# A change to a kernel

A Trainium2 kernel in raw Bass. Each change is traced through the code before it is run; then its result is given, and at the end why.

## The inputs

From the reference program:

~~~python
D_MODEL = 1024
BATCH = 1
SEQ = 512
DEPTH = 1
GRID_W = 64
CTX_LEN = 256
N_MIX_GROUPS = 4
D_GROUP = D_MODEL // N_MIX_GROUPS
D_MIX = N_MIX_GROUPS * D_GROUP
A_HEADS = 4
A_QK = 32
A_V = D_GROUP // A_HEADS
Q_BLOCK = 128
ROPE_BASE = 10000.0
B_HEADS = 4
B_DIM = D_GROUP // B_HEADS
WIN_R = 8
WIN_C = 16
POOL_SIZES = (2, 4, 8, 16)
POOL_CH = D_GROUP // len(POOL_SIZES)
HY_CH = D_GROUP
HY_ORDER = 2
HY_SHORT = 3
HY_BANDS = 16
HY_EMB = 1 + 2 * HY_BANDS
HY_HIDDEN = 64
HY_SIN_FREQ = 1.0
HY_MIN_DECAY = math.log(1e-2) / 1.5
HY_MAX_DECAY = math.log(1e-2) / 0.3
D_IN = 2 * A_HEADS * 2 * A_QK + A_HEADS * A_V + 3 * B_HEADS * B_DIM + D_GROUP + (HY_ORDER + 1) * HY_CH
N_EXPERTS = 16
N_EXPERT_GROUPS = 4
TOPK_GROUPS = 1
TOP_K = 2
D_EXPERT = 512
EPS = 1e-6
F32 = jnp.float32
ATTN_HEADS = 8
KV_HEADS = 2
Q_PER_KV = ATTN_HEADS // KV_HEADS
HEAD_DIM = 64
D_ATTN = ATTN_HEADS * HEAD_DIM
D_KV = KV_HEADS * HEAD_DIM
WINDOW = 128
BLOCK = 128
NUM_BUCKETS = 32
D_SSM = 512
def setup_inputs(seed=0):
    out = dict(first_inputs(seed))
    for name, value in second_inputs(seed + 1).items():
        if name != "x":
            out[name + "_2"] = value
    return out
def setup_inputs(seed=0):
    import zlib
    import numpy as np
    out = dict(_drawn_inputs(seed))
    spreads = {}
    factors = {'a_lambda': 8.0,
     'b_rpb': 8.0,
     'norm_gain_2': 8.0,
     'b_gate_2': 8.0,
     'attn_sink_2': 8.0,
     'rel_bias_table_2': 3.624,
     'ssm_a_re_2': 64.0,
     'ssm_a_im_2': 47.6,
     'ssm_log_dt_2': 49.744,
     'ssm_b_re_2': 64.0,
     'ssm_b_im_2': 64.0,
     'ssm_c_re_2': 64.0,
     'ssm_c_im_2': 64.0,
     'b_glu_2': 39.57}
    for name, (base, spread) in spreads.items():
        noise = np.random.default_rng([zlib.crc32(name.encode()), seed]).standard_normal(out[name].shape)
        drawn = base * np.exp(spread * noise) if base else spread * noise
        out[name] = jnp.asarray(drawn.astype(out[name].dtype))
    for name, factor in factors.items():
        out[name] = (out[name] * factor).astype(out[name].dtype)
    return out
~~~

## The kernel

This version passes the check below. Parts that the changes do not touch are left out, as marked.

~~~python
from contextlib import ExitStack
import math
import numpy as np
import concourse.bass as bass
from concourse import mybir
F32 = mybir.dt.float32
F32R = mybir.dt.float32r
ALU = mybir.AluOpType
ACT = mybir.ActivationFunctionType
AX_X = mybir.AxisListType.X
P = 128
D = 1024
KD = D // P
T = 512
C = 256
TC = T + C
QT = T // P
# ... lines 18 to 50 left out
for _name, _n in (("ada_b", 48), ("norm1_g", 8), ("norm2_g", 8), ("final_g", 8), ("c", 8), ("c_ctx", 8),
                  ("pool_scale", 2), ("short_w", 18), ("short_b", 6), ("hy_skip", 4), ("f_b1", 1), ("f_b2", 1),
# ... lines 53 to 63 left out
SLABS = ([("ada", j) for j in range(4)] + [("w_in", j) for j in (3, 4, 0, 1, 2)] + [("ada", j) for j in range(4, 12)]
         + [("w_out", j) for j in range(2)]
# ... lines 66 to 68 left out
def turns(a, n):
    yield from [("s", 0, c) for c in range(2 if a == "a" else 1)]
    for i in range(n + 1):
# ... lines 72 to 86 left out
        if a == "b" and i >= 7 and i % HEADS == 3:
            yield ("ot", i // HEADS - 1)
def unit_of(a, turn):
# ... lines 90 to 94 left out
    if kind == "ot_a":
        return ("a", "ot"), "act"
    if kind == "s" and a == "g":
        turn = turn[0:2]
    return (a, *turn), ("dve" if kind == "o" else "act")
def units_of_block_one():
# ... lines 101 to 106 left out
    u += [(("aq",), "act"), (("ak",), "act"), (("aq_rot",), "dve"), (("ak_rot",), "dve"), (("ak_ctx",), "act")]
    u += [(("av", 0), "act"), (("av", 1), "act"), (("bq",), "act"), (("bk",), "act"), (("bk_ctx",), "act")]
    u += [(("bv", 0), "act"), (("bv", 1), "act")]
    u += [(("u_tr", 0), "act")] + [(("fwd", 0, f), "dve") for f in range(QT)]
# ... lines 111 to 120 stand in the diff
class Units:
    def __init__(self, units):
        self.at, self.released = {}, {}
        self.order = [k for k, _ in units]
# ... lines 125 to 127 left out
        for n, (key, engine) in enumerate(units):
            self.at[key] = n
            count[engine] += 1
            self.released[key] = count[engine]
# ... lines 132 to 141 left out
GQ = GP // Q_SSM
CH = 16
# ... lines 144 to 157 left out
def enumerate_rounds(n):
    i = 0
    for turn in turns("g", n):
# ... lines 161 to 164 left out
        elif turn == ("s", 1, 0):
# ... lines 166 to 172 left out
    for i, turn in enumerate_rounds(n):
# ... lines 174 to 187 left out
def two_blocks(nc, xT_d, ctxT_d, slabs_d, vec_d, row_d, small_d, tab_d, bias_b_d, moe_d, g_bias_d, ssm_B_d,
               ssm_C_d, u_scr, y_scr, token_list, stream_rows, y_rows, out_d):
    U = Units(units_of_block_one() + units_after_moe())
    slab_at = {k: n for n, k in enumerate(SLABS)}
    with ExitStack() as ctx:
# ... lines 193 to 199 left out
        def sem(name):
            return ctx.enter_context(nc.semaphore(name))
        PS = ctx.enter_context(nc.psum_tensor("PS", [P, 2 * PSLOTS, 512], F32))
        xT = sb("xT", [P, KD, T])
# ... lines 204 to 208 left out
        ones = sb("ones", [P, P])
# ... lines 210 to 221 left out
        arena = sb("arena", [P, 26640 + 1056 + 512])
        mixT = hT[:, :, 0:T]
        def region(start, shape):
            n = int(np.prod(shape))
            assert start + n <= arena.shape[1], (start, shape)
            names = "abcd"[:len(shape)]
            flat = arena[:, start:start + n]
            if len(shape) == 1:
                return flat
            return flat.rearrange(f"p ({' '.join(names)}) -> p {' '.join(names)}",
                                  **{c: s for c, s in zip(names, shape)})
        R_FWD, R_INV, R_KS, R_HY, R_QKV = 0, 4096, 8192, 12288, 12288 + 6160
        R_POOL, R_TMP = R_QKV + 8192, R_QKV + 8192 + 1056
        fwd = region(R_FWD, [2, QT, 512])
        inv = region(R_INV, [2, QT, 512])
        filt = region(R_INV, [QT, 2, 2, HY])
        spec = region(R_KS, [QT, 2, 512])
        f_b3 = region(R_HY, [2, 2, HY])
        decay = region(R_HY + 1024, [QT, HY])
        z_emb = region(R_HY + 2048, [512])
        f_w = region(R_HY + 2560, [64 + 64 + 1024])[0:HY_HID]
        f_small = region(R_HY + 3712, [2, T])[0:HY_HID]
        even_odd = region(R_QKV, [2, QT, 2, HY])
        sq = region(R_HY, [KD, TC])
        hy_raw = region(R_HY, [6, T + 2])
        hy_tm = region(R_HY, [QT, HY])
        hy_Y = region(R_HY + 1024, [QT, 2, HY])
        hy_u = region(R_HY + 6 * (T + 2), [6, T])
        rope = region(R_INV, [2, T])
        rot = region(R_INV + 1024, [P])
        raw_qk = region(R_INV + 1152, [4, T])
        rope_t = region(R_INV + 1152 + 2048, [T])
        q_a = region(R_QKV, [2, T])
        k_a = region(R_QKV + 1024, [2, TC])
        v_a = region(R_QKV + 2560, [KT, 256])
        q_b = region(R_QKV + 4096, [2, T])
        k_b = region(R_QKV + 5120, [2, TC])
        v_b = region(R_QKV + 6656, [KT, 256])
        prob = region(R_FWD, [2, 2, TC])
        probT = region(R_FWD + 3072, [TC])
        ada_row = post[0:2].rearrange("p a b -> p (a b)")
        bias_b = region(R_INV, [HEADS, BIAS_ROWS * GRID_W])
        pool_u = region(R_POOL, [2, T + 2 * POOL_PAD])
        pool_s = region(R_KS, [2, 2, T + 2 * POOL_PAD])
        pool_d = region(R_KS + 2112, [2, T])
        pool_w = region(R_KS + 3136, [2, P])
        pool_inv = region(R_HY, [2, T])
# ... lines 269 to 274 stand in the diff
        taken = region(12288, [D])
        taken_T = region(13312, [KD, P])
        moe_gT = region(14336, [DE // P, P])
        moe_g = region(14848, [DE])
        moe_s = region(15360, [DE])
# ... lines 280 to 341 left out
        def rounded(x):
            return bass.AP(twin[x.tensor.name], x.offset, x.ap)
        def as_float(x):
            return rounded(x).bitcast(F32)
        def split_weights(key):
            name, m = key
            if name == "branch":
                n = ("mg", m // 4)
                w = slab(n).rearrange("p (b k c) -> p b k c", b=2, k=4)
                return n, [w[:, c, :, P * (m % 4):P * (m % 4) + P] for c in range(2)]
            n = ("g" if name == "gate" else "out2", m // 2)
            w = slab(n).rearrange("p (k c) -> p k c", k=KD)
# ... lines 354 to 356 left out
        def V(name, lo=0, hi=None):
            a, b = VEC[name]
            return vec[:, a + lo:(b if hi is None else a + hi)]
# ... lines 360 to 363 left out
        s_act_read = sem("s_act_read")
# ... lines 365 to 390 left out
        s_sq = sem("s_sq")
# ... lines 392 to 400 left out
        s_gate = sem("s_gate")
# ... lines 402 to 410 left out
        s_pool_d = sem("s_pool_d")
        s_x1 = sem("s_x1")
# ... lines 413 to 453 left out
        s_x3 = sem("s_x3")
        s_final = sem("s_final")
        s_out = sem("s_out")
        s_uscr = sem("s_uscr")
# ... lines 458 to 463 stand in the diff
        s_m_hi, s_m_lo = sem("s_m_hi"), sem("s_m_lo")
        s_ug = sem("s_ug")
        s_bc = sem("s_bc")
        s_prep = sem("s_prep")
# ... lines 468 to 471 left out
        def bank(key, half):
            return PS[:, 2 * U.slot(key) + half, :]
        def both(key):
            s = U.slot(key)
            return PS[:, 2 * s:2 * s + 2, :].rearrange("p a b -> p (a b)")
        def banks_free(eng, key):
            was = U.before(key)
            if was is not None:
                eng.wait_ge(s_act_read if U.by[was] == "act" else s_dve_read, U.released[was])
        def read(eng, key):
            eng.wait_ge(s_act_read if U.by[key] == "act" else s_dve_read, U.released[key])
        def filled(eng, key):
            eng.wait_ge(s_filled, U.full(key))
        def slab(key):
            n = slab_at[key]
            return ring[:, n % RING, :]
        def slab_here(eng, key):
            n = slab_at[key]
            eng.wait_ge(s_slab[n % RING], 16 * (n // RING + 1))
        last_unit = {**{("ada", j): ("ada", j) for j in range(12)}, ("w_in", 3): ("hy", 0), ("w_in", 4): ("hy", 2), ("w_in", 0): ("ak_ctx",),
                     ("w_in", 1): ("bq",), ("w_in", 2): ("bv", 1), ("w_out", 0): ("wo", 1), ("w_out", 1): ("wo", 3),
# ... lines 493 to 498 left out
        def _(sp):
# ... lines 500 to 513 left out
            sp.dma_start(arena[:, R_HY:R_HY + 1024], row_d[:, ROW["f_b3"][0]:]).then_inc(s_decay_in, 16)
# ... lines 515 to 519 left out
            sp.dma_start(xT[:], xT_d).then_inc(s_x, 16)
# ... lines 521 to 541 left out
            sp.dma_start(pool_w, small_d["pool_w"]).then_inc(s_pool_in, 16)
# ... lines 543 to 573 left out
            for h in range(GQA_HEADS):
# ... lines 575 to 579 left out
                if h % 2:
# ... lines 581 to 584 left out
                    for s in range(STEP):
                        rows = slice(CH * s, CH * s + CH)
# ... lines 587 to 605 left out
        def _(pool):
            nc.gpsimd.memset(ones[:], 1.0).then_inc(s_const, 1)
# ... lines 608 to 624 left out
            for level, half in enumerate((1, 1, 2, 4)):
# ... lines 626 to 636 left out
                rows = slice(64 * half_of, 64 * half_of + 64)
                nc.gpsimd.tensor_tensor(pool_d[rows, group, :], dst[rows, group, POOL_PAD:POOL_PAD + T],
                                        pool_inv[rows, group, :], ALU.mult).then_inc(s_pool, 1)
                n += 1
                pool.wait_ge(s_pool, n)
                nc.gpsimd.tensor_tensor(pool_d[rows, group, :], pool_d[rows, group, :],
                                        pool_u[rows, group, POOL_PAD:POOL_PAD + T], ALU.subtract).then_inc(s_pool_d, 1)
                pool.wait_ge(s_pool_d, level + 1)
# ... lines 645 to 686 left out
            for q in range(Q_SSM):
                pairs = slice(GQ * q, GQ * q + GQ)
# ... lines 689 to 710 left out
                for d in range(2):
# ... lines 712 to 733 left out
                    times(out[1], out[1], tmp, ALU.subtract)
                pool.sem_inc(s_prep, 1)
        @block.scalar
        def _(act):
# ... lines 738 to 743 left out
            nc.scalar.activation(silu_c[:, :, 0], V("c"), ACT.Silu).then_inc(s_silu, 1)
            nc.scalar.activation(silu_c[:, :, 1], V("c_ctx"), ACT.Silu).then_inc(s_silu, 1)
            def ada_copy(j):
# ... lines 747 to 749 left out
                nc.scalar.activation(ada_row, bank(("ada", j), 0)[0:2, :], ACT.Copy).then_inc(s_act_read, 1)
# ... lines 751 to 759 left out
            for t in range(QT):
# ... lines 761 to 763 left out
                nc.scalar.activation(filt[:, t], filt[:, t], ACT.Square).then_inc(s_filt_sq, 1)
            def spectrum(f):
                filled(act, ("spec", f))
                nc.scalar.activation(spec[:, f].rearrange("p a b -> p (a b)"), both(("spec", f)),
                                     ACT.Copy).then_inc(s_act_read, 1)
# ... lines 769 to 771 left out
            for k in range(KD):
                if k % 4 == 0:
                    spectrum(k // 4)
                nc.scalar.activation(sq[:, k, 0:T], xT[:, k], ACT.Square).then_inc(s_sq, 1)
                nc.scalar.activation(sq[:, k, T:TC], hT[:, k, T:TC], ACT.Square).then_inc(s_sq, 1)
# ... lines 777 to 786 left out
            def copy_unit(key, dst, src, scale=1.0):
                filled(act, key)
                nc.scalar.activation(dst, src, ACT.Copy, scale=scale).then_inc(s_act_read, 1)
            def two(key, n=512):
                s = U.slot(key)
# ... lines 792 to 799 left out
            for c in range(6):
                nc.scalar.activation(hy_u[:, c], hy_raw[:, c, 1:T + 1], ACT.Identity, bias=V("short_b", c, c + 1),
                                     scale=V("short_w", 6 + c, 7 + c)).then_inc(s_conv0, 1)
# ... lines 803 to 813 left out
            nc.scalar.activation(lam[:, 2:4], lam[:, 0:2], ACT.Exp).then_inc(s_lam_e, 1)
            def out_tr(a, qt):
                key = (a, "ot", qt)
                filled(act, key)
                first = 0 if a == "a" else 2
# ... lines 819 to 830 stand in the diff
                        act.wait_ge(s_max, j + 1)
                        if i >= 2:
                            filled(act, (a, "t", i - 2))
                        elif a == "b":
                            filled(act, ("a", "t", n - 2 + i))
                        nc.scalar.activation(prob[:, i % 2, c], both(key)[:, 0:TC], ACT.Exp,
                                             bias=stat[:, j % 8, 0:1], scale=A_SCALE if a == "a" else 1.0,
                                             accum_out=stat[:, j % 8, 1:2]).then_inc(s_act_read, 1)
                    elif turn[0] == "t":
# ... lines 840 to 842 left out
                        elif a == "b":
                            filled(act, ("a", "o", n - 1))
                        nc.scalar.activation(probT, both(key)[:, 0:TC], ACT.Copy).then_inc(s_act_read, 1)
                    elif turn[0] == "ada":
                        ada_copy(i)
                    elif turn[0] == "ot_a":
                        filled(act, key)
                        nc.scalar.activation(mixT[:, 0:2], both(key).rearrange("p (a b) -> p a b", a=2),
                                             ACT.Copy).then_inc(s_act_read, 1)
                    elif turn[0] == "ot":
                        out_tr(a, i)
                if a == "a":
# ... lines 855 to 865 stand in the diff
            root(4, rstd[:, 0:T])
            for k in range(KD):
                act.wait_ge(s_hmul, 2 * KD + k + 1)
                nc.scalar.activation(hT[:, k, 0:T], hT[:, k, 0:T], ACT.Identity,
                                     bias=mod[:, 24 + k, 0:1]).then_inc(s_h, 1)
            read(act, ("router",))
            nc.scalar.activation(rt_score, rt_score, ACT.Exp).then_inc(s_exp_r, 1)
            for t in range(QT):
# ... lines 874 to 879 left out
            nc.scalar.activation(taken_flat, PS[:, 2:4, :].rearrange("p a b -> p (a b)"), ACT.Copy).then_inc(s_taken_T, 1)
            with act.Fori(0, tiles) as j:
# ... lines 882 to 884 left out
                nc.scalar.activation(taken_flat, PS[:, 2:4, :].rearrange("p a b -> p (a b)"),
                                     ACT.Copy).then_inc(s_taken_T, 1)
                act.wait_ge(s_moe_y, j + 1)
                act.wait_ge(s_rows, 16 * j + 16)
                nc.scalar.activation(y_tile[:, 0:512], PS[:, 6, :], ACT.Copy).then_inc(s_y_act, 1)
# ... lines 890 to 892 left out
            for j, key in enumerate((("n3",), ("n4",))):
                for k in range(KD):
                    act.wait_ge(s_x2, KD * j + k + 1)
                    nc.scalar.activation(sq[:, k, 0:T], xT[:, k], ACT.Square).then_inc(s_sq, 1)
                root(5 + j, rstd[:, 0:T])
            read(act, ("n4",))
            nc.scalar.activation(ssm_p[:, 9], V("log_dt"), ACT.Exp).then_inc(s_ssm_e, 1)
            act.wait_ge(s_ssm_a, 1)
            nc.scalar.activation(ssm_p[:, 9], ssm_p[:, 0], ACT.Exp).then_inc(s_ssm_e, 1)
            nc.scalar.activation(ssm_p[:, 10], ssm_p[:, 0], ACT.Exp, scale=float(STEP)).then_inc(s_ssm_e, 1)
# ... lines 903 to 909 left out
            nc.scalar.activation(k_g[:, 0], bank(key, 0), ACT.Copy)
            nc.scalar.activation(k_g[0:64, 1], bank(key, 0)[64:128], ACT.Copy)
            nc.scalar.activation(k_g[64:128, 1], bank(key, 0)[0:64], ACT.Copy)
            nc.scalar.activation(v_g.rearrange("p a b -> p (a b)"), bank(key, 1), ACT.Copy).then_inc(s_act_read, 1)
            for j in range(2):
                copy_unit(("u", j), u_T[:, 2 * j:2 * j + 2], two(("u", j)))
            for name, z in (("za", z_a), ("zs", z_s)):
                for j in range(2):
                    filled(act, (name, j))
                    nc.scalar.activation(z[:, 2 * j:2 * j + 2], two((name, j)), ACT.Silu).then_inc(s_act_read, 1)
            n = GQA_HEADS * QT
            def ssm_step(kind, q, j=None):
# ... lines 922 to 924 left out
                elif kind == "kern":
                    filled(act, key)
                    for g2 in range(2):
                        ins = nc.scalar.activation(
                            ssm_K[0:CH].rearrange("p (a b) c -> p a b c", b=2)[:, 2 * j:2 * j + 2, g2],
                            bank(key, g2)[0:CH, 0:2 * LAGS * CH].rearrange("p (a c) -> p a c", a=2), ACT.Copy)
                    ins.then_inc(s_act_read, 1)
                elif kind == "sv":
# ... lines 933 to 935 left out
                    for r in range(2):
                        src = bank(key, r).rearrange("p (a k) -> p a k", k=NCH)
                        nc.scalar.activation(ssm_V[:, r, 0:GQ], src[:, 0:GQ], ACT.Copy)
                        ins = nc.scalar.activation(ssm_V[:, r, GQ:, ::-1], src[:, GQ:], ACT.Copy)
                    ins.then_inc(s_act_read, 1)
                else:
                    filled(act, key)
                    for g2 in range(2):
                        for a_ in range(2):
                            dst = hT[:, 2 * q + a_, T:TC].rearrange("p (b g k) -> p b g k", b=2, g=2)[:, :, g2]
                            src = bank(key, g2)[:, 2 * NCH * a_:2 * NCH * a_ + 2 * NCH].rearrange("p (b k) -> p b k", b=2)
                            ins = nc.scalar.activation(dst, src, ACT.Copy)
                    ins.then_inc(s_act_read, 1)
            for round_, turn in enumerate_rounds(n):
# ... lines 950 to 956 left out
                if turn[0] == "s":
# ... lines 958 to 963 left out
                    nc.scalar.activation(g_prob[:, i % 2, 0:cols], bank(key, 0)[:, 0:cols], ACT.Exp,
                                         bias=stat[:, i % 8, 0:1], accum_out=stat[:, i % 8, 1:2]).then_inc(s_act_read, 1)
                elif turn[0] == "t":
# ... lines 967 to 969 left out
                    nc.scalar.activation(g_probT.rearrange("p a b -> p (a b)")[:, 0:cols], bank(key, 0)[:, 0:cols],
                                         ACT.Copy).then_inc(s_act_read, 1)
            def gate(m):
# ... lines 973 to 979 left out
                ins.then_inc(s_act_read, 1)
            def high(n):
                key, whole = split_weights(SPLIT[n])
                slab_here(act, key)
                for c, w in enumerate(whole):
# ... lines 985 to 989 left out
                    nc.scalar.activation(rounded(w_hi[:, c, 0:w.shape[1]]), w, ACT.Copy).then_inc(s_w_hi, 1)
            filled(act, ("sy", Q_SSM - 1))
            for k in range(KD):
                nc.scalar.activation(rounded(h_hi[:, k]), hT[:, k, 0:T], ACT.Copy).then_inc(s_h_hi, 1)
            high(0)
            high(1)
            for c in range(3):
                nc.scalar.activation(rounded(z_hi[c]), z_a[:, c], ACT.Copy).then_inc(s_z_hi, 1)
# ... lines 998 to 1003 left out
            for j in range(2):
# ... lines 1005 to 1009 left out
                ins.then_inc(s_act_read, 1)
            for c in range(4):
                act.wait_ge(s_ssm_out, c + 1)
                if c == 0:
                    nc.scalar.activation(rounded(z_hi[3]), z_a[:, 3], ACT.Copy).then_inc(s_z_hi, 1)
                nc.scalar.activation(rounded(u_hi[:, c]), u_T[:, c], ACT.Copy).then_inc(s_u_hi, 1)
            def merged_high(m):
                act.wait_ge(s_merged, m + 1)
                nc.scalar.activation(rounded(merged_hi[:, m]), merged[:, m], ACT.Copy).then_inc(s_m_hi, 1)
# ... lines 1019 to 1028 left out
            for k in range(KD):
                act.wait_ge(s_x3, k + 1)
                nc.scalar.activation(sq2[:, k], xT[:, k], ACT.Square).then_inc(s_sq, 1)
            root(7, rstd[:, 0:T])
        @block.vector
        def _(dve):
# ... lines 1035 to 1077 left out
            for t in range(QT):
# ... lines 1079 to 1081 left out
                nc.vector.tensor_tensor(even_odd[:, 1, t], filt[:, t, :, 0], filt[:, t, :, 1],
                                        ALU.subtract).then_inc(s_eo, 1)
# ... lines 1084 to 1139 left out
            def spectrum(o):
                for f in range(QT):
# ... lines 1142 to 1153 left out
                    then(nc.vector.tensor_tensor(hy_Y[:, f, 0], hy_Y[:, f, 0], hy_B[:, 1], ALU.subtract))
                    nc.vector.tensor_tensor(hy_Y[:, f, 1], hy_Y[:, f, 1], hy_B[:, 0], ALU.add).then_inc(s_spec, 1)
            def gated(o):
# ... lines 1157 to 1159 left out
                for c in range(2):
                    u = hy_u[:, 4 + c]
                    then(nc.vector.tensor_scalar(u, u, V("hy_skip", 2 * o + c, 2 * o + c + 1), None, ALU.mult))
# ... lines 1163 to 1170 left out
                    dst = u if o == 0 else mixT[:, 6 + c]
                    nc.vector.tensor_tensor(dst, hy_u[:, 2 * o + c], u, ALU.mult).then_inc(s_gate, 1)
# ... lines 1173 to 1175 left out
            then(nc.vector.tensor_tensor(lam[:, 4:5], lam[:, 3:4], lam[:, 2:3], ALU.subtract))
# ... lines 1177 to 1200 left out
            def output(a, i):
# ... lines 1202 to 1206 left out
                else:
                    dst = post[:, qt % 2, VD * h:VD * h + VD]
                    if h == 0 and qt >= 2:
                        filled(dve, (a, "ot", qt - 2))
# ... lines 1211 to 1221 left out
                nc.vector.tensor_scalar(o_root[:], o_root[:], 1.0 / VD, EPS, ALU.mult, ALU.add).then_inc(s_mean, 1)
            def norm_a():
                inverse(3, o_root[:])
                then(nc.vector.tensor_scalar(o_root[:], o_root[:], 1.0 - LAM_INIT, None, ALU.mult))
# ... lines 1226 to 1231 stand in the diff
                if i + 1 < n:
                    row_max("a", i + 1, 0, 2 * i + 2)
                if i < n:
                    combine(i)
# ... lines 1236 to 1241 left out
            then(nc.vector.scalar_tensor_tensor(out=gain2[:], in0=mod[:, 32:40, 0], scalar=1.0,
                                                in1=V("norm2_g"), op0=ALU.add, op1=ALU.mult))
            mean_a()
            row_max("b", 0, 0, 2 * n)
            for i in range(n + 1):
                if i + 1 < n:
                    row_max("b", i + 1, 0, 2 * n + i + 1)
                if i >= 1:
# ... lines 1250 to 1255 stand in the diff
                for c in range(2):
                    m = 2 * j + c
                    ins = nc.vector.scalar_tensor_tensor(out=xT[:, m], in0=bank(key, c), scalar=mod[:, 16 + m, 0:1],
                                                         in1=xT[:, m], op0=ALU.mult, op1=ALU.add)
# ... lines 1260 to 1267 left out
            for k in range(KD):
                nc.vector.scalar_tensor_tensor(out=hT[:, k, 0:T], in0=xT[:, k], scalar=gain2[:, k:k + 1],
# ... lines 1270 to 1276 left out
            nc.vector.tensor_tensor(rt_score, by_tile, rt_a[:, 0:QT, None].broadcast_to([P, QT, EXPERTS]),
                                    ALU.subtract).then_inc(s_dve_read, 1)
# ... lines 1279 to 1327 left out
            then(nc.vector.tensor_tensor_scan(rk_incl, ones[:, 0:EXPERTS], rk_n, 0.0, ALU.mult, ALU.add))
            then(nc.vector.tensor_tensor(rk_first, rk_incl, rk_n, ALU.subtract))
# ... lines 1330 to 1498 left out
            def g_out(i):
                key = ("g", "o", i)
                h, nb = i // QT, i % QT
                rows = slice(64 * (h % 2), 64 * (h % 2) + 64)
# ... lines 1503 to 1506 left out
                nc.vector.tensor_tensor(dst, bank(key, 0)[rows, 0:P], dst, ALU.mult).then_inc(s_dve_read, 1)
# ... lines 1508 to 1581 left out
            def low(n):
                _, whole = split_weights(SPLIT[n])
                for c, w in enumerate(whole):
                    dve.wait_ge(s_w_hi, 2 * n + c + 1)
                    nc.vector.tensor_tensor(rounded(w), w, as_float(w_hi[:, c, 0:w.shape[1]]), ALU.subtract).then_inc(s_w_lo, 1)
            for k in range(KD):
                dve.wait_ge(s_h_hi, k + 1)
                nc.vector.tensor_tensor(rounded(hT[:, k, 0:T]), hT[:, k, 0:T], as_float(h_hi[:, k]), ALU.subtract).then_inc(s_h_lo, 1)
            low(0)
            low(1)
            def z_low(c):
                dve.wait_ge(s_z_hi, c + 1)
                nc.vector.tensor_tensor(rounded(z_a[:, c]), z_a[:, c], as_float(z_hi[c]), ALU.subtract).then_inc(s_z_lo, 1)
# ... lines 1595 to 1613 left out
            for c in range(4):
                dve.wait_ge(s_u_hi, c + 1)
                nc.vector.tensor_tensor(rounded(u_T[:, c]), u_T[:, c], as_float(u_hi[:, c]), ALU.subtract).then_inc(s_u_lo, 1)
            def merged_low(m):
                dve.wait_ge(s_m_hi, m + 1)
                nc.vector.tensor_tensor(rounded(merged[:, m]), merged[:, m], as_float(merged_hi[:, m]), ALU.subtract).then_inc(s_m_lo, 1)
# ... lines 1620 to 1653 left out
        def _(pe):
            def start_unit(key):
                assert key == U.order[units_done[0]], (key, U.order[units_done[0]])
                units_done[0] += 1
                banks_free(pe, key)
            units_done = [0]
            def products(out, pairs, last=False):
                for n, (lhsT, rhs) in enumerate(pairs):
                    ins = nc.tensor.matmul(out, lhsT, rhs, start=(n == 0), stop=(n == len(pairs) - 1))
                if last:
                    ins.then_inc(s_filled, 1)
                return ins
# ... lines 1666 to 1692 left out
            for t in range(QT):
                key = ("f3", t)
                start_unit(key)
                for o in range(2):
                    products(bank(key, o), [(f_small[:, 1, P * t:P * t + P], f_w[:, 128 + 512 * o:640 + 512 * o])],
                             last=(o == 1))
# ... lines 1699 to 1706 left out
            def spectra(f):
                key = ("spec", f)
                start_unit(key)
                for cs in range(2):
                    products(bank(key, cs), [(fwd[:, cs, t, P * f:P * f + P],
                                              even_odd[:, cs, t].rearrange("p a b -> p (a b)")) for t in range(QT)],
                             last=(cs == 1))
# ... lines 1714 to 1719 left out
            for j in range(4):
                o, c = j // 2, j % 2
                products(bank(key, 0)[:, 2 * j:2 * j + 2],
                         [(filt[:, t, o, d, P * c:P * c + P], ones[:, 0:2]) for t in range(QT) for d in range(2)],
                         last=(j == 3))
            key = ("n1",)
            start_unit(key)
            for k in range(KD):
                pe.wait_ge(s_sq, 2 * k + 2)
# ... lines 1729 to 1733 left out
            def chunk(w, col, ctx_cols, out, last, first_time=False):
# ... lines 1735 to 1748 left out
            def tokens(name, w, col):
                for j in range(2):
# ... lines 1751 to 1753 left out
                    for t in tiles:
                        products(both(key)[:, 256 * (t % 4):256 * (t % 4) + 256],
                                 [(hT[:, k, P * t:P * t + P], w[:, k, col:col + 256]) for k in range(KD)],
                                 last=(t == tiles[-1]))
            def w_in(j):
                slab_here(pe, ("w_in", j))
                return slab(("w_in", j)).rearrange("p (k c) -> p k c", k=KD)
# ... lines 1761 to 1769 left out
            for name, at in (("aq", 0), ("ak", 2)):
# ... lines 1771 to 1775 left out
                for c in range(2):
                    products(bank(key, c), [(rot, raw_qk[:, at + c])], last=(c == 1))
# ... lines 1778 to 1785 left out
            def transform(o):
# ... lines 1787 to 1790 left out
                else:
                    pe.wait_ge(s_gate, 2)
# ... lines 1793 to 1797 left out
                for f in range(QT):
# ... lines 1799 to 1802 left out
                    for cs in range(2):
                        products(bank(key, 0)[:, HY * cs:HY * cs + HY],
                                 [(fwd[:, cs, t, P * f:P * f + P], hy_tm[:, t]) for t in range(QT)], last=(cs == 1))
            def inverse(o):
# ... lines 1807 to 1809 left out
                for c in range(2):
                    products(bank(key, c), [(hy_Y[:, f, cs, P * c:P * c + P], inv[:, cs, f])
                                            for cs in range(2) for f in range(QT)], last=(c == 1))
# ... lines 1813 to 1818 left out
            def scores(a, i, c):
# ... lines 1820 to 1826 left out
                rows = slice(lo, lo + (32 if a == "a" else 64))
                q, k = (q_a, k_a) if a == "a" else (q_b, k_b)
                products(bank(key, 0), [(q[rows, h // 2, P * qt:P * qt + P], k[rows, h // 2, 0:T])])
                products(bank(key, 1)[:, 0:C], [(q[rows, h // 2, P * qt:P * qt + P], k[rows, h // 2, T:TC])],
                         last=True)
            def out_tr(a, qt):
                key = (a, "ot", qt)
                start_unit(key)
                read(pe, ("b", "o", HEADS * qt + HEADS - 1))
                for c in range(2):
# ... lines 1837 to 1842 stand in the diff
                    if turn[0] == "s":
                        scores(a, turn[1], turn[2])
                    elif turn[0] == "t":
                        start_unit(key)
                        if a == "a":
# ... lines 1848 to 1853 left out
                    elif turn[0] == "o":
# ... lines 1855 to 1858 left out
                        products(bank(key, 0)[:, 0:VD],
                                 [(probT[:, P * t:P * t + P], v[:, t, VD * h:VD * h + VD]) for t in range(KT)], last=True)
                    elif turn[0] == "ada":
                        ada(i)
                    elif turn[0] == "ada_tr":
                        ada_tr(i)
                    elif turn[0] == "ot_a":
# ... lines 1866 to 1869 left out
                                ins = nc.tensor.transpose(bank(key, c)[:, P * t:P * t + P],
                                                          o_a[:, t, P * c:P * c + P], ident[:])
                        ins.then_inc(s_filled, 1)
                    else:
# ... lines 1874 to 1895 stand in the diff
                pe.wait_ge(s_sq, 2 * KD + k + 1)
                ins = nc.tensor.matmul(bank(key, 0), ones[:], sq[:, k, 0:T], start=(k == 0), stop=(k == KD - 1))
            ins.then_inc(s_filled, 1)
            key = ("router",)
            start_unit(key)
            pe.wait_ge(s_router_in, 16)
            pe.wait_ge(s_h, 3 * KD)
            for t in range(QT):
                products(bank(key, 0)[:, EXPERTS * t:EXPERTS * t + EXPERTS],
                         [(hT[:, k, P * t:P * t + P], router_w[:, k]) for k in range(KD)], last=(t == QT - 1))
# ... lines 1906 to 1916 left out
            for t in range(QT):
                products(bank(key, 0)[:, EXPERTS * t:EXPERTS * t + EXPERTS],
                         [(ones[:], picked[:, b]) for b in range(t)] + [(rt_tab[:, 0:P], picked[:, t])])
            products(bank(key, 1)[:, 0:EXPERTS], [(ones[:], picked[:, t]) for t in range(QT)], last=True)
# ... lines 1921 to 1933 left out
            with pe.Fori(0, tiles) as j:
                pe.wait_ge(s_taken_T, j + 1)
                pe.wait_ge(s_moe_w[0], 16 * j + 16)
                products(PS[:, 0, :], [(taken_T[:, k], w1[:, k]) for k in range(KD)]).then_inc(s_w1x, 1)
                pe.wait_ge(s_moe_w[1], 16 * j + 16)
                products(PS[:, 1, :], [(taken_T[:, k], w3[:, k]) for k in range(KD)]).then_inc(s_w3x, 1)
# ... lines 1940 to 1947 left out
                for c in range(2):
                    ins = products(PS[:, 6 + c, :], [(moe_gT[:, k], w2[:, k, 512 * c:512 * c + 512]) for k in range(DE // P)])
# ... lines 1950 to 1960 left out
            def square_sums(key, x, first):
                start_unit(key)
                for k in range(KD):
                    pe.wait_ge(s_sq, first + k + 1)
                    ins = nc.tensor.matmul(bank(key, 0), ones[:], x[:, k, 0:T], start=(k == 0), stop=(k == KD - 1))
                ins.then_inc(s_filled, 1)
            square_sums(("n3",), sq, 3 * KD)
            square_sums(("n4",), sq, 4 * KD)
            pe.wait_ge(s_h2, KD)
            def features(key, parts):
                start_unit(key)
                for c, (w, col) in enumerate(parts):
                    products(bank(key, c), [(w[:, k, col:col + P], hT[:, k, 0:T]) for k in range(KD)],
                             last=(c == len(parts) - 1))
            def in2(j):
                slab_here(pe, ("in2", j))
                return slab(("in2", j)).rearrange("p (k c) -> p k c", k=KD)
# ... lines 1978 to 1983 left out
            products(bank(key, 0), [(w[:, k, 0:P], hT[:, k, 0:T]) for k in range(KD)])
            for t in range(QT):
                products(bank(key, 1)[:, P * t:P * t + P],
                         [(hT[:, k, P * t:P * t + P], w[:, k, P:2 * P]) for k in range(KD)], last=(t == QT - 1))
# ... lines 1988 to 2006 left out
            def ssm_kern(q, j):
# ... lines 2008 to 2012 left out
                for g2 in range(2):
                    rows = slice(64 * g2, 64 * g2 + 64)
# ... lines 2015 to 2027 left out
            def ssm_sv(q):
# ... lines 2029 to 2033 left out
                for r in range(2):
                    for dg in range(2 * GQ):
                        for g2 in range(2):
                            rows = slice(64 * g2, 64 * g2 + 64)
# ... lines 2038 to 2040 left out
            def ssm_sy(q):
# ... lines 2042 to 2046 left out
                for g2 in range(2):
                    rows = slice(64 * g2, 64 * g2 + 64)
# ... lines 2049 to 2057 left out
            def g_scores(i):
                key = ("g", "s", i)
                h, nb = i // QT, i % QT
                rows = slice(64 * (h % 2), 64 * (h % 2) + 64)
# ... lines 2062 to 2067 left out
            for round_, turn in enumerate_rounds(n):
# ... lines 2069 to 2085 left out
                else:
                    start_unit(key)
                    read(pe, ("g", "t", i))
                    rows = slice(64 * (h % 2), 64 * (h % 2) + 64)
# ... lines 2090 to 2092 left out
            def split_unit(n):
# ... lines 2094 to 2102 left out
                for c, w in enumerate(whole):
# ... lines 2104 to 2112 left out
                    pairs = []
                    for k in range(w.shape[1]):
                        w_h, w_l = rounded(w_hi[:, c, k]), rounded(w[:, k])
# ... lines 2116 to 2233 left out
    key = np.arange(GRID_W)
# ... lines 2235 to 2284 left out
~~~

## The check

Each version is built for the chip and then run in the instruction-level simulator with its race detector on. The run must end, and the outputs must be finite and agree with the reference within bounds. A version can fail by a data race, a semaphore race, a deadlock, NaN or inf, wrong values, a read of memory that it has not written, or a refusal by the build. The simulator fills memory that was never written with NaN and refuses most reads of bytes that still belong to an earlier tile.

## Change 1, to the kernel above

~~~diff
--- before.py
+++ after.py
@@ -111,10 +111,11 @@
     u += [(("inv", 0), "dve"), (("u_tr", 1), "act")] + [(("fwd", 1, f), "dve") for f in range(QT)]
     u += [(("inv", 1), "dve")]
     for a in ("a", "b"):
+        if a == "b":
+            u += [(("pm",), "act")]
         u += [unit_of(a, turn) for turn in turns(a, QT * HEADS)]
         if a == "b":
             u += [((a, "ot", QT - 1), "act")]
-    u += [(("pm",), "act")]
     u += [(("wo", j), "dve") for j in range(4)]
     u += [(("n2",), "dve"), (("router",), "dve")] + [(("h_tr", t), "act") for t in range(QT)] + [(("rank",), "dve")]
     return u
@@ -269,6 +270,11 @@
         hy_B = region(R_TMP, [2, HY])
         o_a = region(R_HY + 1024, [QT, 256])
         o_a2 = region(R_HY + 2048, [QT, 256])
+        mix_early = region(R_HY + 3072, [6, T])
+        mix_late = region(R_FWD, [2, T])
+        mix_hi = [mix_early[:, 0], mix_early[:, 1], mix_late[:, 0], mix_late[:, 1],
+                  mix_early[:, 2], mix_early[:, 3], mix_early[:, 4], mix_early[:, 5]]
+        wo_hi = [region(R_QKV + 4096 * j, [KD, 512]) for j in range(2)]
         h_rows = region(0, [QT, D])
         moe_y = region(0, [QT, D])
         moe_hi = region(8192, [QT, D])
@@ -458,6 +464,8 @@
         s_chunk = sem("s_chunk")
         s_w_hi = sem("s_w_hi")
         s_w_lo = sem("s_w_lo")
+        s_mix_hi, s_mix_lo = sem("s_mix_hi"), sem("s_mix_lo")
+        s_wo_hi, s_wo_lo = sem("s_wo_hi"), sem("s_wo_lo")
         s_h_hi, s_h_lo = sem("s_h_hi"), sem("s_h_lo")
         s_z_hi, s_z_lo = sem("s_z_hi"), sem("s_z_lo")
         s_u_hi, s_u_lo = sem("s_u_hi"), sem("s_u_lo")
@@ -819,12 +827,38 @@
                 nc.scalar.activation(mixT[:, first:first + 2, P * qt:P * qt + P],
                                      bank(key, 0)[:, 0:2 * P].rearrange("p (a b) -> p a b", a=2),
                                      ACT.Copy).then_inc(s_act_read, 1)
+            def mix_high(c):
+                nc.scalar.activation(rounded(mix_hi[c]), mixT[:, c], ACT.Copy).then_inc(s_mix_hi, 1)
+            def wo_high(j, chunk):
+                rows = slice(2 * chunk, 2 * chunk + 2)
+                w = slab(("w_out", j)).rearrange("p (k c) -> p k c", k=KD)
+                nc.scalar.activation(rounded(wo_hi[j][:, rows]), w[:, rows], ACT.Copy).then_inc(s_wo_hi, 1)
+            def pool_mix_out():
+                key = ("pm",)
+                filled(act, key)
+                for g in range(2):
+                    ins = nc.scalar.activation(mixT[:, 4 + g], bank(key, g), ACT.Copy, scale=V("pool_scale", g, g + 1))
+                ins.then_inc(s_act_read, 1)
             n = QT * HEADS
             for a in ("a", "b"):
                 base = 0 if a == "a" else 2 * n
+                if a == "b":
+                    pool_mix_out()
                 for turn in turns(a, n):
                     key, reader = unit_of(a, turn)
                     i = turn[-1]
+                    if a == "b" and turn[0] == "t" and i == 4:
+                        act.wait_ge(s_act_read, U.released[("a", "ot")])
+                        for c in (0, 1, 4):
+                            mix_high(c)
+                    elif a == "b" and turn[0] == "t" and i == 5:
+                        act.wait_ge(s_gate, 4)
+                        for c in (5, 6, 7):
+                            mix_high(c)
+                    elif a == "b" and turn[0] == "t" and 6 <= i <= 9:
+                        if i == 6:
+                            slab_here(act, ("w_out", 0))
+                        wo_high(0, i - 6)
                     if turn[0] == "s":
                         _, i, c = turn
                         j = base + (2 * i + c if a == "a" else i)
@@ -855,11 +889,12 @@
                     root(3, o_root[:])
                 else:
                     out_tr(a, QT - 1)
-            key = ("pm",)
-            filled(act, key)
-            for g in range(2):
-                ins = nc.scalar.activation(mixT[:, 4 + g], bank(key, g), ACT.Copy, scale=V("pool_scale", g, g + 1))
-            ins.then_inc(s_act_read, 1)
+            read(act, ("b", "ot", QT - 1))
+            for c in (2, 3):
+                mix_high(c)
+            slab_here(act, ("w_out", 1))
+            for chunk in range(4):
+                wo_high(1, chunk)
             for k in range(KD):
                 act.wait_ge(s_x1, k + 1)
                 nc.scalar.activation(sq[:, k, 0:T], xT[:, k], ACT.Square).then_inc(s_sq, 1)
@@ -1226,6 +1261,15 @@
                 then(nc.vector.tensor_tensor(oh, oh, o_root[:, :, None].broadcast_to([P, QT * HEADS, VD]), ALU.mult))
                 nc.vector.tensor_tensor(oh, oh, R("subln")[:, None, :].broadcast_to([P, QT * HEADS, VD]),
                                         ALU.mult).then_inc(s_o, 1)
+            def mix_low(c, m):
+                dve.wait_ge(s_mix_hi, m + 1)
+                nc.vector.tensor_tensor(rounded(mixT[:, c]), mixT[:, c], as_float(mix_hi[c]), ALU.subtract).then_inc(s_mix_lo, 1)
+            def wo_low(j, chunk):
+                rows = slice(2 * chunk, 2 * chunk + 2)
+                w = slab(("w_out", j)).rearrange("p (k c) -> p k c", k=KD)
+                dve.wait_ge(s_wo_hi, 4 * j + chunk + 1)
+                nc.vector.tensor_tensor(rounded(w[:, rows]), w[:, rows], as_float(wo_hi[j][:, rows]),
+                                        ALU.subtract).then_inc(s_wo_lo, 1)
             for c in range(2):
                 row_max("a", 0, c, c)
             for i in range(n + 1):
@@ -1250,6 +1294,18 @@
                     output("b", i - 1)
                 if i == 0:
                     norm_a()
+                if i == 6:
+                    for m, c in enumerate((0, 1, 4)):
+                        mix_low(c, m)
+                elif i == 7:
+                    for m, c in enumerate((5, 6, 7)):
+                        mix_low(c, 3 + m)
+                elif 8 <= i <= 11:
+                    wo_low(0, i - 8)
+            for m, c in enumerate((2, 3)):
+                mix_low(c, 6 + m)
+            for chunk in range(4):
+                wo_low(1, chunk)
             for j in range(4):
                 key = ("wo", j)
                 filled(dve, key)
@@ -1837,6 +1893,12 @@
                     ins = nc.tensor.transpose(bank(key, 0)[:, P * c:P * c + P], post[:, qt % 2, P * c:P * c + P], ident[:])
                 ins.then_inc(s_filled, 1)
             for a in ("a", "b"):
+                if a == "b":
+                    key = ("pm",)
+                    start_unit(key)
+                    pe.wait_ge(s_pool_d, 4)
+                    for g in range(2):
+                        products(bank(key, g), [(pool_w[:, g], pool_d[:, g])], last=(g == 1))
                 for turn in turns(a, n):
                     key, _ = unit_of(a, turn)
                     i = turn[-1]
@@ -1874,22 +1936,20 @@
                         out_tr(a, i)
                 if a == "b":
                     out_tr(a, QT - 1)
-            key = ("pm",)
-            start_unit(key)
-            pe.wait_ge(s_pool_d, 4)
-            for g in range(2):
-                products(bank(key, g), [(pool_w[:, g], pool_d[:, g])], last=(g == 1))
             for j in range(4):
                 key = ("wo", j)
                 start_unit(key)
                 if j == 0:
-                    read(pe, ("pm",))
-                    pe.wait_ge(s_gate, 4)
-                slab_here(pe, ("w_out", j // 2))
+                    pe.wait_ge(s_mix_lo, KD)
                 w = slab(("w_out", j // 2)).rearrange("p (k c) -> p k c", k=KD)
                 for c in range(2):
                     col = 256 * (j % 2) + P * c
-                    products(bank(key, c), [(w[:, k, col:col + P], mixT[:, k]) for k in range(KD)], last=(c == 1))
+                    pairs = []
+                    for k in range(KD):
+                        w_h, w_l = rounded(wo_hi[j // 2][:, k, col:col + P]), rounded(w[:, k, col:col + P])
+                        pairs += [(w_h, rounded(mix_hi[k])), (w_h, rounded(mixT[:, k])), (w_l, rounded(mix_hi[k]))]
+                    pe.wait_ge(s_wo_lo, 4 * (j // 2) + 4)
+                    products(bank(key, c), pairs, last=(c == 1))
             key = ("n2",)
             start_unit(key)
             for k in range(KD):
~~~

### Trace

1. The hunks, in order.
- Units: `("pm",)` moves from after block b to before b's units.
- Regions: `mix_early` (6x512), `mix_late` (2x512), the list `mix_hi`, and `wo_hi[0..1]` (8x512 each), all in `arena`.
- Semaphores: `s_mix_hi`, `s_mix_lo`, `s_wo_hi`, `s_wo_lo`.
- Act: `mix_high`, `wo_high` and `pool_mix_out` are added. They are called before b, at b turns t4 to t9, and after b. The old pm copy goes.
- Vector: `mix_low` and `wo_low` at i = 6 to 11 and after the loop.
- PE: the pm product moves before b. The `wo` units use three products per k, and the waits on `("pm",)`, `s_gate` and the slab go, replaced by `s_mix_lo` and `s_wo_lo`.

2. The pm move. The unit list places pm just before b's turns. PE calls `start_unit(("pm",))` before b's turns, and act calls `pool_mix_out()` at the same place. The assert on `U.order` holds, and act's release count for pm comes after block a's. `s_pool_d` must reach 4, and it is incremented once per level by Pool over four levels. Pool's program does not wait on b in the printed lines. `pool_d` is 10304..11328 and `pool_w` 11328..11584, neither moved. This closes on the printed order.

3. Addresses. R_HY = 12288, R_QKV = 18448, R_POOL = 26640.
- `mix_early` starts at 15360 and ends at 18432.
- `mix_late` is 0..1024.
- `wo_hi[0]` is 18448..22544 and `wo_hi[1]` is 22544..26640.
The arena has 28208 columns and did not grow, so there is no space question.

4. Does `wo_hi[0]` hit live attention data? `q_a` is 18448..19472, `k_a` 19472..21008 and `v_a` 21008..22544: exactly the block a operands. The first write is at b's t6. Act has by then waited for b's t units, which PE issues after all block a outputs; the PSUM page of the Trainium skill says matmuls complete in program order. `wo_hi[1]` covers `q_b`, `k_b`, `v_b` (22544..26640). It is written only after `read(act, ("b", "ot", QT - 1))`, which follows the last b output. Both close.

5. Does `mix_late` hit `prob` (0..3072)? It is written only for c = 2 and 3, after the same `read` of the last `ot`, when every t unit is finished. This closes there.

6. Does `mix_early` hit earlier owners? `o_a` ends at 14336 and `o_a2` at 15360, both below it. `hy_u` is 15372..18444 and overlaps. Its last readers are the `gated(1)` products on Vector, counted in `s_gate`. Vector then does all of block a, and act has waited on `s_max` values from b before t4, on a strict FIFO queue. c = 5, 6, 7 also wait `s_gate` 4. No live reader of `hy_u` remains.

7. Handshake counts. Act increments `s_mix_hi` for c in the order 0, 1, 4, 5, 6, 7, 2, 3. Vector waits for 1..3, 4..6, then 7 and 8 in the same c order. `s_wo_hi` goes 1..4 for slab 0, 5..8 for slab 1; `wo_low` waits `4 * j + chunk + 1`, so 1..8. PE waits `s_mix_lo` 8, then `s_wo_lo` 4 or 8. Totals match and one engine increments each. Vector at i = 6 needs act's t4, and at i = 8 needs act's t6; neither depends on a later Vector trip in the printed code. The turn that places `ot_a` is left out, so its position before t4 cannot be checked.

8. Values. Each product sums hi*hi, hi*lo, lo*hi for each k, starting once and stopping once through `products`. `mixT[4]` and `mixT[5]` are written by act in `pool_mix_out`. Act's own read-back waits for a release of `("a","ot")`, which lies after pm in count if `ot_a` is a b turn. Weight slabs: act waits `slab_here`, Vector waits act, and PE waits Vector, so the removed PE slab wait is covered transitively.

9. What writes the new operands' bytes after the new writes? The next user of R_HY is `sq = region(R_HY, [KD, TC])`, 12288..18432. Slice `sq[:, k, 0:T]` begins at 12288 + 768k. For k = 3 it is 14592..15104, below `mix_early`. For k = 4 it is 15360..15872, exactly `mix_early[:, 0]`, which is `mix_hi[0]`. For k = 5 it is 16128..16640, for k = 7 17664..18176, all inside `mix_early`. Before the change PE's `wo` units read only the slab and `mixT`, so `sq` could be written beside them.

10. Is act's write of `sq[:, 4]` held until PE is done with `mix_hi[0]`? Its wait is `act.wait_ge(s_x1, k + 1)`, so 5. Vector forms x1 rows m = 2j + c after `filled(dve, ("wo", j))`; m = 4 belongs to j = 2. The increment line itself is left out, but the threshold k + 1 with eight rows fits one count per row. Value 5 then shows only that unit `("wo", 2)` is filled and its first row is done.

11. PE at that time is in `("wo", 3)`. It waits for free banks and `s_wo_lo` 8, already reached for j = 2, then runs 24 matmuls per column half, each k reading `rounded(mix_hi[k])` twice. The second half (c = 1) starts over at `mix_hi[0]`. PE does not wait for `s_x1` or act's squares there. Act's Square into 15360..15872 and PE's read of the same bytes are therefore unordered, and they can overlap in time since Vector's row work on unit 2 runs while PE computes unit 3. k = 5 has the same gap (`s_x1` 6, still unit 2) over 16128..16640, across `mix_early[:, 1]` and `[:, 2]`. For k = 6 and 7 the wait implies unit 3 filled.

12. Does another wait on act close it? Between `wo_high(1, 3)` and the `sq` loop act has only the `s_x1` waits. `wo_low` and `mix_low` order Vector's reads, not PE's. None closes it.

13. Weighing: counts, attention overlaps and values close. The `sq` overwrite of `mix_early` beside unit `("wo", 3)` stays open on the printed lines and is missed by every wait, so the race detector is forecast to report it before any final comparison. The residual doubt is the omitted `s_x1` increment line and the place of `ot_a`.

Verdict before the run: it fails with a data race (chance of passing: 12 in 100).

### Result

The version failed with a data race.

~~~text
RaceCondition: Single-core race (core 0)
WRITE(arena) without proper synchronization with prior op READ(arena_r_51) which is PE instruction #1251, but this WRITE is only synchronized with PE instructions through #1248.
Prior Instruction I-5764 :  PE Matmult out=[dt.float32@PS_set+1024:[[4096, 128], [1, 512]]] in=[dt.float32r@arena_r_51_set+15360:[[28208, 128], [1, 512]], dt.float32r@ring_r_50_set+256:[[12288, 128], [1, 128]]] start_tensor_calc=False stop_tensor_calc=False tile_size=(128, 128) tile_position=(0, 0) 
Current Instruction I-1195 : ACT Activation wait:S[s_x1]>=5 out=[dt.float32@arena_set+15360:[[28208, 128], [1, 512]]] in=[dt.float32@xT_set+2048:[[4096, 128], [1, 512]], 0, 1, 0] func=ActivationFunctionType.Square  update:S[s_sq]++1
~~~

## Trying a fix

Steps 10 and 11 found this fault: the Square at `s_x1` >= 5 writes 15360, while PE #1251, the third product of `("wo", 3)`, still reads it; only #1248 is covered. Act must wait for that unit before `k == 4`; later slices follow in queue order.

~~~diff
--- before.py
+++ after.py
@@ -898,4 +898,6 @@
             for k in range(KD):
                 act.wait_ge(s_x1, k + 1)
+                if k == 4:
+                    filled(act, ("wo", 3))
                 nc.scalar.activation(sq[:, k, 0:T], xT[:, k], ACT.Square).then_inc(s_sq, 1)
             root(4, rstd[:, 0:T])
~~~

The last matmul of `("wo", 3)` raises `s_filled` after every read of `mix_early`, so the Squares for `k` of 4 to 7 follow them; slices 0 to 3 end at 15104. No cycle arises, because the unit needs only finished weights and banks that Vector frees without act. No count changes. A left-out load into the bytes of `wo_hi` or `mix_late` could still hold a second race that this one hid, which is the main doubt. Chance of passing: 80 in 100.

The patched version passed the check.

The pass confirms that the wait on `("wo", 3)` closes the race, and no second fault appeared; the patched version was not run on a chip. The patch cures the fault and gives up the overlap of squares 4 and 5 with unit 3. Waiting for `s_x1` 7 at `k == 4` would likely serve too. The forecast's "banks that Vector frees without act" guessed at left-out slot lines; if slots rotate, act's last `out_tr` frees them, before the squares.

## Why change 1 failed

The deciding rule is the check's: a write needs synchronization with every earlier read of its bytes by another engine, and a semaphore count covers only the work behind it. Before the change, disjoint bytes protected the squares, so an early `s_x1` sufficed. The Trainium skill's architecture page says engines run in parallel and that unsynchronised access to the same memory is a real hazard. A chip could therefore multiply squares in place of mix values.

The trace in hindsight. Steps 9 to 11 decided it: the overlap, the threshold reached in unit 2, and PE's reads in unit 3.

The message names a read in the first half (`c` = 0), which step 11's account of unit 3 covers.

Step 10's count of one `s_x1` per row rested on an omitted line, and steps 7 and 8 left the place of `ot_a` open. The message bears out what step 10 drew from that count: the wait for `s_x1` >= 5 covers PE only through #1248, the last matmul of unit 2. The patched version leaves the place of `ot_a` as it was, so its simulator pass settles that doubt for the check. The overlap at k = 5 that step 11 also found is closed by the wait at `k == 4`, since ScalarE issues that square later on the same queue.

To carry over. When new operands of a matmul loop are placed in a reused region, compare their addresses with what the next phase writes there, and check whether that writer's wait covers the last matmul unit that reads them or only an earlier unit's output.
